# A change to a kernel

A Trainium2 kernel in raw Bass. Each change is traced through the code before it is run; then its result is given, and at the end why.

## The inputs

From the reference program:

~~~python
D_MODEL = 1024
BATCH = 1
SEQ = 256
DEPTH = 1
SSM_D_INNER = D_MODEL
SSM_HEAD_DIM = 64
SSM_HEADS = SSM_D_INNER // SSM_HEAD_DIM
SSM_GROUPS = 4
SSM_D_STATE = 128
SSM_CONV = 4
SSM_CHUNK = 128
SSM_CONV_DIM = SSM_D_INNER + 2 * SSM_GROUPS * SSM_D_STATE
SB_HEAD_DIM = 128
SB_HEADS = 4
SB_QBLK = 128
NSA_HEAD_DIM = 64
NSA_Q_HEADS = 8
NSA_KV_HEADS = 2
CMP_STRIDE = 16
CMP_LEN = 2 * CMP_STRIDE
SEL_BLOCK = 64
N_SEL = 8
WINDOW = 512
NSA_QBLK = 32
D_FF = 11 * D_MODEL // 4
FFN_CONV = 3
NORM_EPS = 1e-6
NEG = -1e30
BIG = 1e30
IN_SPLIT_SIZES = (SSM_D_INNER, SSM_CONV_DIM, SSM_HEADS, 3 * SB_HEADS * SB_HEAD_DIM,
                  NSA_Q_HEADS * NSA_HEAD_DIM, 6 * NSA_KV_HEADS * NSA_HEAD_DIM, 3 * NSA_Q_HEADS, 3 * D_MODEL)
D_IN = sum(IN_SPLIT_SIZES)
DIFF_HEADS = 4
DIFF_HEAD_DIM = 64
DIFF_WIDTH = DIFF_HEADS * 2 * DIFF_HEAD_DIM
FOX_HEADS = 8
FOX_HEAD_DIM = 64
FOX_WIDTH = FOX_HEADS * FOX_HEAD_DIM
MIX_WIDTH = DIFF_WIDTH + FOX_WIDTH
D_FF_2 = 4 * D_MODEL
def setup_inputs(seed=0):
    out = dict(first_inputs(seed))
    for name, value in second_inputs(seed + 1).items():
        if name != "x":
            out[name + "_2"] = value
    return out
def setup_inputs(seed=0):
    import zlib
    import numpy as np
    out = dict(_drawn_inputs(seed))
    spreads = {}
    factors = {'ssm_conv_b': 4.544,
     'ssm_norm': 3.914,
     'cmp_pos_k': 64.0,
     'cmp_pos_v': 30.805,
     'post_mix_norm': 2.853,
     'pre_ffn_norm': 3.006,
     'ffn_conv_b': 13.972,
     'post_ffn_norm': 13.892,
     'b_f_2': 44.312,
     'lam_q1_2': 200.0,
     'lam_k1_2': 3.288,
     'lam_q2_2': 22.4,
     'cmp_w1_k': 3.688,
     'cmp_w2_k': 3.757,
     'ln_attn_pre_2': 3.599,
     'lam_k2_2': 8.0,
     'subln_g_2': 23.929,
     'ln_attn_post_2': 15.787,
     'ln_mlp_pre_2': 5.159,
     'ln_mlp_post_2': 18.785}
    for name, (base, spread) in spreads.items():
        noise = np.random.default_rng([zlib.crc32(name.encode()), seed]).standard_normal(out[name].shape)
        drawn = base * np.exp(spread * noise) if base else spread * noise
        out[name] = __import__('jax').numpy.asarray(drawn.astype(out[name].dtype))
    for name, factor in factors.items():
        out[name] = (out[name] * factor).astype(out[name].dtype)
    return out
~~~

## The kernel

This version passes the check below. Parts that the changes do not touch are left out, as marked.

~~~python
import math
from contextlib import ExitStack
import numpy as np
import concourse.bass as bass
from concourse import mybir
F32 = mybir.dt.float32
F32R = mybir.dt.float32r
ALU = mybir.AluOpType
ACT = mybir.ActivationFunctionType
AX = mybir.AxisListType
T, D, P = 256, 1024, 128
KC = D // P
# ... lines 13 to 15 left out
SSM_H, SB_H, NSA_H, CMP_N = 16, 4, 8, 15
# ... lines 17 to 21 left out
SLOPES = [2.0 ** (-8.0 * (h + 1) / NSA_H) for h in range(NSA_H)]
UNITS = ([("sbq", i) for i in range(2)] + [("sbk", i) for i in range(2)] + [("sbv", i) for i in range(2)]
# ... lines 24 to 26 left out
U_FFN1 = len(UNITS)
U_FFN1_END = U_FFN1 + UP1 + DOWN1
UNITS2 = ([(n, i) for i in range(2) for n in ("dq", "dk", "dv")]
          + [(n, i) for i in range(2) for n in ("fq", "fk", "fv")] + [("wo2", i) for i in range(4)])
U_FFN2 = U_FFN1_END + len(UNITS2)
# ... lines 32 to 34 left out
BANK, _uses = {}, [0, 0, 0]
for _n, _name in enumerate(UNITS):
    BANK[_name] = (_n % 3, _uses[_n % 3])
    _uses[_n % 3] += 1
FFN1_BANK0 = list(_uses)
# ... lines 40 to 42 left out
    BANK[_name] = (_n % 3, _uses[_n % 3])
    _uses[_n % 3] += 1
FFN2_BANK0 = list(_uses)
# ... lines 46 to 76 left out
    for tb in range(2):
# ... lines 78 to 99 left out
def program(nc, stream, params, consts, cmpw, x_in, out):
    ctx = ExitStack()
    with ctx:
        sems = {}
        def S(name):
            if name not in sems:
                sems[name] = ctx.enter_context(nc.semaphore(name))
            return sems[name]
# ... lines 108 to 119 left out
        area = sb("area", [P, 58 * 256])
# ... lines 121 to 124 left out
        scratch = nc.dram_tensor("t5_rows", (4, P, 384), F32, kind="Internal").ap()
# ... lines 126 to 128 left out
        po = pb("po", [P, 512])
        def V(kib, *dims):
            n = int(np.prod(dims))
            o = int(kib * 256)
            ap = area[:, o:o + n]
            if len(dims) == 1:
                return ap
            names = "abcd"[:len(dims)]
            return ap.rearrange(f"p ({' '.join(names)}) -> p {' '.join(names)}",
                                **dict(zip(names[1:], dims[1:])))
# ... lines 139 to 148 left out
        def prm_(name):
            o, w = PCOLS[name]
            return prm[:, o:o + w]
# ... lines 152 to 154 left out
        ident, ones, gt, le = cst_("ident"), cst_("ones"), cst_("gt"), cst_("le")
# ... lines 156 to 158 left out
        x_tok, sq = V(0, 2, D), V(8, KC, T)
# ... lines 160 to 164 left out
        xbc = V(36, 16, T)
        xc = [V(52, 2, T), V(54, 2, T)]
        xs_tok, xdt = V(0, 2, D), V(8, 2, D)
# ... lines 168 to 170 left out
        kk, cm, vv = V(52, 2, T), V(54, 2, T), V(56, 2, T)
# ... lines 172 to 180 left out
        yT, sqy = V(20, KC, T), V(28, KC, T)
        sq_ffn = V(36, KC, T)
        fx, facc, fg, fu = V(0, 2, T), V(4, 2, T), V(8, T), V(10, 2, T)
        upd = [V(16, T), V(17, T)]
        dq, dk, dv = V(0, 4, T), V(4, 4, T), V(8, 2, 512)
        fq, fk, fv = V(12, 4, T), V(16, 4, T), V(20, 2, 512)
        t5 = V(44, 4, 384)
        sm2 = [V(30, 2, 384), V(33, 2, 384)]
        pr2 = [V(36, 2, 384), V(39, 2, 384)]
# ... lines 190 to 197 stand in the diff
        small40 = small(2, 40)
        dtx, dt_, dta = small(2, 16), small(2, 16), small(2, 16)
# ... lines 200 to 215 left out
        class Order:
            def __init__(self, eng, name):
                self.eng, self.sem, self.n = eng, S(name), 0
            def did(self, ins):
                ins.then_inc(self.sem, 1)
                self.n = self.n + 1
            def sync(self):
                self.eng.wait_ge(self.sem, self.n)
# ... lines 224 to 233 left out
        def claim(pe, region, name):
            k = USE[region].index(name)
            if k:
                pe.wait_ge(S(f"{region}_read"), k)
        def written(ins, region):
            ins.then_inc(S(f"{region}_written"), 1)
        def await_psum(eng, region, name):
            eng.wait_ge(S(f"{region}_written"), USE[region].index(name) + 1)
        def read(ins, region):
            ins.then_inc(S(f"{region}_read"), 1)
# ... lines 244 to 250 left out
        def _(sp):
# ... lines 252 to 275 left out
            out_rows = out.rearrange("b (tb p) d -> (b p) tb d", p=P)
# ... lines 277 to 279 left out
                sp.dma_start(out_rows[:, :, cols], x_tok[:, :, cols]).then_inc(S("out_stored"), 16)
# ... lines 281 to 286 stand in the diff
                    gp.wait_ge(S("acc_copied"), 4 if n == 3 else 8)
                else:
                    for i in range(4):
# ... lines 290 to 296 stand in the diff
                if i:
                    gp.wait_ge(S("conv_odd"), i)
                blk = 2 * i + 1
                for s_ in (1, 2, 3):
# ... lines 301 to 307 stand in the diff
                                           ALU.mult))
# ... lines 309 to 324 stand in the diff
                else:
                    gp.wait_ge(S("T_written"), USE["T"].index(f"seg{g - 1}") + 1)
# ... lines 327 to 332 stand in the diff
                await_value(gp, ("br", n))
                G.did(gp.tensor_tensor(m_[:, 0, :], m_[:, 0, :], m_[:, 1, :], ALU.add))
# ... lines 335 to 341 stand in the diff
                    gp.wait_ge(S("tap_product"), c * 2 + s_)
                    if s_ == 2:
                        gp.wait_ge(S("value_tap1"), c + 1)
                    gp.tensor_tensor(facc[:, 1, s_:T], facc[:, 1, s_:T], tap[:, s_ - 1, 0:T - s_], ALU.add)\
                        .then_inc(S("value_tap1" if s_ == 1 else "value_taps"), 1)
            value_taps(0)
            await_read(gp, "O", "t5")
# ... lines 349 to 361 stand in the diff
                elif j >= 2:
                    gp.wait_ge(S("S_written"), USE["S"].index(f"f{j - 2}") + 1)
# ... lines 364 to 370 stand in the diff
            def unit_ready(u):
# ... lines 372 to 402 left out
            def run_unit(name, gate=None):
                u = UIDX[name]
                b, n = BANK[name]
                unit_ready(u)
                bank_free(b, n)
                if name[0] in ("sbv", "vv", "z", "dv", "fv"):
                    unit_a(u % SLOTS, b)
                else:
# ... lines 411 to 426 stand in the diff
                written(pe.matmul(po[:, 256:512], ones, dgr[:, :, :], start=True, stop=True), "O")
            def operand_gate(n):
                def gate(k):
# ... lines 430 to 436 stand in the diff
                    bank_free(b[j][0], b[j][1])
                for k in range(KC):
                    gate(k)
                    for j in range(2):
                        slot = (u + j) % SLOTS
                        for nb in range(2):
                            mm = three_acc(pj[b[j][0]][:, nb * T:(nb + 1) * T], slot, k * 256 + nb * P, k,
# ... lines 444 to 457 stand in the diff
                return pe.matmul(o_, w_lo[:, slot, c:c + P], a_hi[:, k, :], start=False, stop=last,
                                 skip_group_check=True)
            pe.wait_ge(S("base_loaded"), 16)
            claim(pe, "S", "x")
            for tb in range(2):
                pe.wait_ge(S(f"x_loaded{tb}"), 16)
# ... lines 464 to 484 left out
            def narrow_turn(use, n):
                claim(pe, "O", use)
                await_read(pe, "O", "dt" if n == 40 else "flog")
                for tb in range(2):
                    mm = transpose(po[:, tb * 64:tb * 64 + n], narrow[0:n, tb * P:(tb + 1) * P])
                written(mm, "O")
# ... lines 491 to 497 left out
            def sb_later(p):
                claim(pe, "T", f"sb{p}")
                pe.wait_ge(S("sb_lk_ready"), p + 1)
                for hh in range(2):
                    pe.matmul(pt[:, hh, 0:256], gt, sb_lk[p][:, hh, 0:256], start=True, stop=True)
                    pe.matmul(pt[:, hh, 128:256], ones, sb_lk[p][:, hh, 256:384], start=False, stop=True,
                              skip_group_check=True)
                    mm = pe.matmul(pt[:, hh, 256:384], gt, sb_lk[p][:, hh, 256:384], start=True, stop=True)
                written(mm, "T")
            def sb_apply(p):
                claim(pe, "O", f"sb{p}")
                pe.wait_ge(S("sb_w_ready"), p + 1)
                for hh in range(2):
                    h = 2 * p + hh
# ... lines 512 to 518 stand in the diff
                run_unit(n)
            for n in (("sbq", 0), ("sbq", 1), ("sbk", 0), ("sbk", 1)):
                await_value(pe, n)
            sb_scores(0)
            run_unit(("xbc", 1))
# ... lines 524 to 530 left out
            run_unit(("xbc", 3))
            sb_apply(1)
            for i in range(4, 8):
                run_unit(("xbc", i))
# ... lines 535 to 543 stand in the diff
                for m in range(4):
                    blk = (q % 2) * 4 + m
                    mm = transpose((ps, pt)[q // 2][:, q % 2, m * P:(m + 1) * P],
                                   xbc[:, blk, (q // 2) * P:(q // 2 + 1) * P])
# ... lines 548 to 556 stand in the diff
            written(mm, "T")
            for g in range(4):
                mm = pe.matmul(ps[:, 0, g * P:(g + 1) * P], xbc[:, 8 + g, P:T], xbc[:, 12 + g, P:T],
                               start=True, stop=True)
            written(mm, "S")
# ... lines 562 to 639 left out
            def nsa_scores(r):
                j, b = r // 2, r % 2
                claim(pe, "S", f"n{r}")
                if r == 0:
                    await_value(pe, ("kk", 0))
# ... lines 645 to 701 left out
                pe.wait_ge(S("mix_hi"), k + 1)
                pe.wait_ge(S("mix_lo"), k + 1)
# ... lines 704 to 712 stand in the diff
            def block_out(nb):
                return acc[nb // 2][:, (nb % 2) * T:(nb % 2 + 1) * T]
            def down(slot, chunk, first=False):
                for kc in range(2):
                    for nb in range(8):
                        mm = three_acc(block_out(nb), slot, kc * D + nb * P, chunk + kc,
                                       first and kc == 0 and nb % 2 == 0, False)
                mm.then_inc(S("unit_done"), 1)
            def last_down(slot, chunk, n):
                for nb in range(8):
                    for kc in range(2):
# ... lines 724 to 739 stand in the diff
            def hidden_ready(n):
                pe.wait_ge(S("u_hi"), n)
                pe.wait_ge(S("u_lo"), n)
            def ffn1_step(i, odd, first=False):
                u = i * 3 + (u0 - 1)
# ... lines 745 to 755 left out
                ffn1_step(j * 2 + 2, False)
# ... lines 757 to 763 stand in the diff
            run_unit(("dv", 0))
            narrow_turn("flog_tok", 8)
            def d_scores(h):
                claim(pe, "S", f"d{h}")
                if h == 0:
                    pe.wait_ge(S("acc_copied"), 4)
                if h % 2 == 0:
                    await_value(pe, ("dq", h // 2))
                    await_value(pe, ("dk", h // 2))
# ... lines 773 to 869 left out
            def up2(u, slot, b, n, gate=None):
                unit_ready(u)
# ... lines 872 to 878 stand in the diff
                unit_ready(u)
                hidden_ready(i + (UP1 + 1))
                down(slot, chunk, first)
            def ffn2_step(i, m, q, first=False):
                up2(i * 2 + (v0 - 2), (v0 - 2 + 2 * q) % 3, q, m + FFN2_BANK0[q])
# ... lines 884 to 901 left out
        def _(act):
            A = Order(act, "act_order")
            def split(base, m=0):
# ... lines 905 to 908 left out
                act.activation(w_hi[:, slot, :], w_raw[:, slot, :], ACT.Copy).then_inc(S("w_hi_done"), 1)
            ahead_of = [0]
            def ahead(name_or_u):
                u = UIDX[name_or_u] if isinstance(name_or_u, tuple) else name_or_u
                while ahead_of[0] <= min(u + 2, N_UNITS - 1):
                    split(ahead_of[0])
                    ahead_of[0] += 1
                return u
            def token_major(name, dst):
# ... lines 918 to 920 left out
                for tb in range(2):
                    ins = act.activation(dst[:, tb, :], pj[b][:, tb * 256:(tb + 1) * 256], ACT.Copy,
                                         scale=rcol[:, tb:tb + 1])
                ins.then_inc(S(f"pj_read{b}"), 1)
            def operand(n, gname, sq_t):
                g = prm_(gname)
                for k in range(KC):
                    act.wait_ge(S("x_ready"), KC * n + k + 1)
                    act.activation(a_hi[:, k, :], xT[:, k, :], ACT.Copy, scale=g[:, k:k + 1]).then_inc(S("opnd_hi"), 1)
                    act.activation(sq_t[:, k, :], xT[:, k, :], ACT.Square).then_inc(S("sq_ready"), 1)
            def root(n):
                await_psum(act, "O", f"norm{n}")
# ... lines 933 to 945 left out
            def conv_first(i):
                ahead(("xbc", i))
                await_value(act, ("xbc", i))
                for m in range(2):
                    blk = 2 * i + m
                    act.activation(xbc[:, blk, :], xc[i % 2][:, m, :], ACT.Identity,
                                   bias=prm_("cb")[:, blk:blk + 1], scale=prm_("cw")[:, 48 + blk:49 + blk])\
# ... lines 953 to 959 stand in the diff
                A.did(act.activation(sb_l[p], ps[:, :, 0:384], ACT.Abs))
                A.sync()
                A.did(act.activation(sb_ls[p], sb_l[p], ACT.Exp, scale=-1.0))
# ... lines 963 to 978 left out
            conv_first(2)
            sb_hi(0)
            sb_exp(1)
            conv_first(3)
# ... lines 983 to 996 stand in the diff
            act.wait_ge(S("dtx_ready"), 1)
            A.did(act.activation(dt_e, dtx, ACT.Abs))
            A.sync()
            A.did(act.activation(dt_e, dt_e, ACT.Exp, scale=-1.0))
            A.sync()
            act.activation(dt_e, dt_e, ACT.Ln, bias=1.0).then_inc(S("dte_ready"), 1)
            act.activation(gate, small40[:, :, 16:40], ACT.Tanh, scale=0.5).then_inc(S("gate_tanh"), 1)
            for q in range(4):
                if q % 2 == 0:
                    await_psum(act, "ST"[q // 2], "xs")
                act.activation(xs_tok[:, q // 2, (q % 2) * 512:(q % 2 + 1) * 512], (ps, pt)[q // 2][:, q % 2, :],
                               ACT.Copy).then_inc(S("xs_tok_ready"), 1)
# ... lines 1009 to 1011 left out
            for g in range(2):
                for half in range(2):
                    act.activation(ck[half * 64:half * 64 + 64, :, g, :], cm[g * 64:g * 64 + 64, :, half:T:2],
                                   ACT.Copy).then_inc(S("ck_ready"), 1)
# ... lines 1016 to 1031 left out
            act.activation(hid_t[0:64, :, 0:30], po[0:64, 0:128].rearrange("p (v x) -> p v x", v=2)[:, :, 0:30],
                           ACT.Tanh, scale=0.5).then_inc(S("hid_tanh"), 1)
# ... lines 1034 to 1039 left out
            for b in set(BANK[("z", i)][0] for i in range(4)):
                act.wait_ge(S(f"pj_read{b}"), max(BANK[("z", i)][1] for i in range(4) if BANK[("z", i)][0] == b) + 1)
# ... lines 1042 to 1053 left out
            act.activation(ry, ssy, ACT.Sqrt, bias=eps_t, scale=1.0 / 256).then_inc(S("y_root"), 1)
            def gm_tanh(i):
# ... lines 1056 to 1058 left out
                act.activation(pair, pair, ACT.Tanh, scale=0.5).then_inc(S("gm_tanh"), 1)
# ... lines 1060 to 1062 left out
            for k in range(KC):
                if k % 4 == 0:
                    await_psum(act, "ST"[k // 4], "yt")
                act.activation(a_hi[:, 8 + k, :], (ps, pt)[k // 4][:, (k // 2) % 2, (k % 2) * T:(k % 2 + 1) * T],
                               ACT.Copy, scale=nw[:, k:k + 1]).then_inc(S("y_hi"), 1)
# ... lines 1068 to 1077 left out
            def nsa_out_hi(j):
                await_psum(act, "O", f"n{j}")
                act.activation(a_hi[:, 20 + j, :], po[:, (j % 2) * T:(j % 2 + 1) * T], ACT.Copy).then_inc(S("y_hi"), 1)
# ... lines 1081 to 1089 left out
            for n in range(8):
                ahead(("br", n))
                act.wait_ge(S("mixed_ready"), n + 1)
                act.activation(a_hi[:, n, :], mixt[n % 2][:, 0, :], ACT.Copy, scale=0.5).then_inc(S("mix_hi"), 1)
            def out_units(tag, n):
                warm_root()
                for i in range(4):
# ... lines 1097 to 1099 left out
                    for m in range(2):
                        act.activation(sqy[:, 2 * i + m, :], pj[b][:, m * T:(m + 1) * T], ACT.Square)\
                           .then_inc(S("sq_ready"), 1)
# ... lines 1103 to 1119 left out
            def up1_taps(c, b, n, first=False):
                act.wait_ge(S(f"pj_read{b}"), n + 1)
                for m in range(2):
                    act.activation(facc[:, m, :], fx[:, m, :], ACT.Identity,
                                   bias=prm[:, bass.ds(c + (fb + m * UP1), 1)],
                                   scale=prm[:, bass.ds(c + (fw + 4 * UP1 + m * UP1), 1)])\
# ... lines 1126 to 1128 left out
                for s_ in (1, 2):
                    act.activation(tap[:, s_ - 1, :], fx[:, 1, :], ACT.Copy,
                                   scale=prm[:, bass.ds(c + (fw + (2 - s_) * 2 * UP1 + UP1), 1)])\
# ... lines 1132 to 1138 left out
            u0 = U_FFN1
# ... lines 1140 to 1193 left out
            def f_out_hi(j):
                await_psum(act, "O", f"f{j}")
                act.activation(a_hi[:, 12 + j, :], po[:, 0:T], ACT.Copy).then_inc(S("mix2_hi"), 1)
# ... lines 1197 to 1233 left out
            act.activation(a_hi[:, 8:12, :], odn, ACT.Copy, scale=1.0 - LAMBDA_INIT).then_inc(S("odn_hi"), 1)
# ... lines 1235 to 1239 left out
            def up2_hi(i, chunk):
                act.wait_ge(S("fu_ready"), i + (UP1 + 1))
                act.activation(a_hi[:, chunk:chunk + 2, :], fu, ACT.Copy).then_inc(S("u_hi"), 1)
            v0 = U_FFN2
# ... lines 1244 to 1258 left out
            for tb in range(2):
                act.activation(x_tok[:, tb, 0:512], (ps, pt)[tb][:, 0, :], ACT.Copy).then_inc(S("out_ready0"), 1)
            act.wait_ge(S("out_turned"), 2)
            act.activation(x_tok[:, 0, 512:1024], ps[:, 1, :], ACT.Copy).then_inc(S("out_ready1"), 1)
        @block.vector
        def _(dve):
# ... lines 1265 to 1271 left out
            def ahead(name_or_u):
                u = UIDX[name_or_u] if isinstance(name_or_u, tuple) else name_or_u
                while ahead_of[0] <= min(u + 2, N_UNITS - 1):
                    split(ahead_of[0])
                    ahead_of[0] += 1
                return u
            def tt(o_, a, b, op):
                return dve.tensor_tensor(o_, a, b, op)
# ... lines 1280 to 1284 left out
            def channel_major(name, dst, scale=None):
# ... lines 1286 to 1288 left out
                ins = tt(dst, two(pj[b]), rbc2, ALU.mult) if scale is None \
                    else stt(dst, two(pj[b]), scale, rbc2, ALU.mult, ALU.mult)
                ins.then_inc(S(f"pj_read{b}"), 1)
            def operand_lo(n, gname, k):
                g = prm_(gname)
# ... lines 1294 to 1300 stand in the diff
                dve.tensor_scalar(dgr[:, 0, :], ident, rcol[:, 0:1], None, ALU.mult)
                dve.tensor_scalar(dgr[:, 1, :], ident, rcol[:, 1:2], None, ALU.mult).then_inc(S("diag_ready"), 1)
                await_psum(dve, "O", f"rbc{n}")
                read(dve.tensor_copy(rbc[:, :], po[:, 256:512]), "O")
                await_read(dve, "O", f"rbc{n}")
# ... lines 1306 to 1312 left out
            read(dve.memset(hid, 0.0), "S")
# ... lines 1314 to 1320 stand in the diff
                channel_major(("sbk", i), sbk[:, 2 * i:2 * i + 2, :])
# ... lines 1322 to 1328 stand in the diff
                    dve.wait_ge(S("conv_tap3"), 2 * (i - 1))
                    dve.wait_ge(S("conv_odd"), i - 1)
                channel_major(("xbc", i), xc[i % 2])
                await_value(dve, ("xbc", i))
# ... lines 1333 to 1335 left out
                for s_ in (1, 2, 3):
                    blk = 2 * i
                    c = (3 - s_) * 16 + blk
                    ins = stt(xbc[:, blk, s_:T], xc[i % 2][:, 0, 0:T - s_], prm_("cw")[:, c:c + 1], xbc[:, blk, s_:T],
                              ALU.mult, ALU.add)
                    if s_ == 3:
                        ins.then_inc(S("conv_even"), 1)
# ... lines 1343 to 1383 left out
            await_read(dve, "O", "dt_tok")
# ... lines 1385 to 1395 left out
            for q in range(4):
                dve.wait_ge(S("xs_tok_ready"), q + 1)
                ins = tt(xdt[:, q // 2, (q % 2) * 512:(q % 2 + 1) * 512].rearrange("p (h c) -> p h c", h=8),
# ... lines 1399 to 1416 left out
            def ssm_out(g):
                await_psum(dve, "O", f"y{g}")
                dve.wait_ge(S("xd_ready"), 1)
# ... lines 1420 to 1442 left out
            for v in range(2):
                ins = stt(hid[0:64, v, :].rearrange("p (g n) -> p g n", g=2)[:, :, 0:15],
# ... lines 1445 to 1458 left out
            for hb in range(2):
                ins = tt(cmp_e[:, :, hb * 64:(hb + 1) * 64], ps[:, hb, 0:128].rearrange("p (t x) -> p t x", t=2),
# ... lines 1461 to 1477 left out
            tt(ce, ce, crc.unsqueeze(2).to_broadcast([P, 16, 16]), ALU.mult).then_inc(S("cmp_p_ready"), 1)
# ... lines 1479 to 1496 left out
            for k in range(KC):
                dve.wait_ge(S("y_hi"), 4 + (k | 1) + 1)
                ins = stt(a_lo[:, 8 + k, :], (ps, pt)[k // 4][:, (k // 2) % 2, (k % 2) * T:(k % 2 + 1) * T],
# ... lines 1500 to 1512 left out
            def scale_probs(idx, p_):
                for t in range(2):
                    cols = slice(0, 128) if t == 0 else slice(128, 384)
                    for hb in range(2):
                        c = t * 2 + hb
                        ins = dve.tensor_scalar(p_[idx % 2][:, hb, cols], p_[idx % 2][:, hb, cols],
                                                rcp[idx % 2][:, c:c + 1], None, ALU.mult)
                ins.then_inc(S("probs_ready"), 1)
            def nsa_soft(r):
                j = r // 2
                await_psum(dve, "S", f"n{r}")
                for hb in range(2):
                    ins = stt(sm[r % 2][:, hb, :], cst_("alibi"), SLOPES[hb * 4 + j], ps[:, hb, 0:384], ALU.mult, ALU.add)
# ... lines 1526 to 1555 left out
            for n in range(8):
# ... lines 1557 to 1561 left out
                stt(m_[:, 0, :], gm[n], 1.0, pj[b][:, 0:T], ALU.add, ALU.mult).then_inc(S("br_ssm_read"), 1)
                stt(m_[:, 1, :], gm[8 + n], 1.0, pj[b][:, T:2 * T], ALU.add, ALU.mult).then_inc(S(f"pj_read{b}"), 1)
                stt(m_[:, 2, :], gm[16 + n], 1.0, ps[:, n % 2, 0:T], ALU.add, ALU.mult).then_inc(S("br_nsa_read"), 1)
# ... lines 1565 to 1568 left out
            def post(n, gname, ready, nxt=None):
# ... lines 1570 to 1573 left out
                for k in range(KC):
                    if k >= 2:
                        dve.wait_ge(S("y_scaled"), 6 * (n // 2) + k - 1)
                    stt(xT[:, k, :], upd[k] if k < 2 else yT[:, k, :], g[:, k:k + 1], xT[:, k, :], ALU.mult, ALU.add)\
                        .then_inc(S(ready), 1)
                    if nxt and k:
                        operand_lo(nxt[0], nxt[1], k - 1)
                if nxt:
# ... lines 1582 to 1593 stand in the diff
                tt(fx, two(pj[b]), rbc2, ALU.mult).then_inc(S(f"pj_read{b}"), 1)
            def up1_taps(c):
                dve.wait_ge(S("gate_tap2"), c + 1)
                for s_ in (1, 2):
# ... lines 1598 to 1610 left out
            u0 = U_FFN1
# ... lines 1612 to 1631 left out
            ffn1_step(2, False)
            with dve.Fori(1, DOWN1 // 2) as j:
# ... lines 1634 to 1647 stand in the diff
            o2 = PCOLS["ws2"][0]
            tt(ws_lo[:, 0:64], prm[:, o2:o2 + 64], ws_hi[:, 0:64].bitcast(F32), ALU.subtract)\
                .then_inc(S("ws_ready"), 1)
            lv = prm_("lam").rearrange("p (a b d) -> p a b d", a=2, b=2)
            lt_ = lamt.rearrange("p (a d) -> p a d", a=2)
# ... lines 1653 to 1660 stand in the diff
            dve.wait_ge(S("lam_exp"), 1)
            V_.did(stt(lamv[:, 4:5], lamv[:, 2:3], LAMBDA_INIT, lamv[:, 3:4], ALU.add, ALU.subtract))
            V_.sync()
            V_.did(dve.tensor_scalar(lamv[:, 5:6], lamv[:, 4:5], -1.0, None, ALU.mult))
            V_.sync()
            V_.did(stt(lamv[:, 6:7], lamv[:, 4:5], 1.0, lamv[:, 5:6], ALU.max, ALU.max))
# ... lines 1667 to 1671 left out
            ahead(("dv", 0))
            await_read(dve, "O", "flog_tok")
# ... lines 1674 to 1680 stand in the diff
            def d_probs(h):
                idx = 8 + h
# ... lines 1683 to 1693 left out
                for t, cols in enumerate(halves):
                    ins = stt(p_[:, 0, cols], p_[:, 1, cols], r_[:, 2 * t + 1:2 * t + 2], p_[:, 0, cols],
                              ALU.mult, ALU.add)
                ins.then_inc(S("probs_ready"), 1)
# ... lines 1698 to 1751 left out
            for q in range(2):
                ins = stt(odn[:, 2 * q:2 * q + 2, :], od[:, 2 * q:2 * q + 2, :], prm_("subln"),
                          ps[:, q, :].rearrange("p (a t) -> p a t", a=2), ALU.mult, ALU.mult)
                if q == 0:
                    ins.then_inc(S("odn_ready"), 1)
# ... lines 1757 to 1759 left out
            stt(a_lo[:, 8:12, :], odn, 1.0 - LAMBDA_INIT, a_hi[:, 8:12, :].bitcast(F32), ALU.mult, ALU.subtract)\
                .then_inc(S("odn_lo"), 1)
# ... lines 1762 to 1773 stand in the diff
                dve.wait_ge(S(f"pj_read{b}"), n + 1)
# ... lines 1775 to 1779 left out
            v0 = U_FFN2
# ... lines 1781 to 1784 left out
            def ffn2_step(i, m, q, first=False):
# ... lines 1786 to 1789 left out
                split(v0 + 1 + 2 * q, m * 2)
            ffn2_step(2, 0, 2, first=True)
            with dve.Fori(1, UP2 // 3) as m:
# ... lines 1793 to 1800 stand in the diff
            dve.tensor_copy(x_tok[:, 1, 512:1024], pt[:, 1, :]).then_inc(S("out_ready1"), 1)
def pack(v):
    def cols(w, c, n=256):
        return w[:, c:c + n].reshape(KC, P, n).transpose(1, 0, 2).reshape(P, KC * n)
# ... lines 1805 to 1848 left out
    def spread(a):
        return a.reshape(-1, P).T
# ... lines 1851 to 1879 left out
~~~

## The check

Each version is built for the chip and then run in the instruction-level simulator with its race detector on. The run must end, and the outputs must be finite and agree with the reference within bounds. A version can fail by a data race, a semaphore race, a deadlock, NaN or inf, wrong values, a read of memory that it has not written, or a refusal by the build. The simulator fills memory that was never written with NaN and refuses most reads of bytes that still belong to an earlier tile. The race detector takes semaphore waits and drains, with what follows from them, as order. Queue order serves between TensorE's matmuls and transposes, except in the row-tile case below; on another engine it does not order a compute instruction's write after an earlier compute instruction's read, whatever the distance. It also counts as data races, when nothing orders them, two engines on one PSUM bank and 32-partition quadrant, reads included; two matmuls from different row tiles of one tiling mode into one bank and quadrant; and two Pool instructions in which different Q7 cores both read or both write the same 16 partitions, the cores being counted from each operand's start partition. A wait on an engine's compute instruction covers its earlier compute instructions. Most reads of SBUF or PSUM bytes last written under another tensor's name are refused, padding included.

## Change 1, to the kernel above

~~~diff
--- before.py
+++ after.py
@@ -190,8 +190,9 @@
         ptr2 = [V(24, 2, 384), V(27, 2, 384)]
         od, odsq, dg8, odn = V(50, 4, T), V(0, 4, T), V(4, 8, P), V(0, 4, T)
         lfle = [V(54, 2, 2, P), V(56, 2, 2, P)]
-        t5_sb, narrow = V(12, 384), V(56, T)
-        tap, conv_tap = V(14, 2, T), V(57, T)
+        t5_sb, narrow = V(12, 384), V(12, T)
+        tap, conv_tap, conv_tap0 = V(14, 2, T), V(57, T), V(56, T)
+        ssq, ssq_last = V(18, T), V(19, T)
         y_tok = x_tok
         rt, rcol, eps_t, warm = small(2), small(2), small(1), small(1)
         dgr = sb("dgr", [P, 2, P])
@@ -281,6 +282,15 @@
             sp.wait_ge(S("out_stored"), 32)
         @block.gpsimd
         def _(gp):
+            G = Order(gp, "pool_order")
+            def sum_squares(n, sq_t):
+                for k in range(1, 6):
+                    gp.wait_ge(S("sq_ready"), KC * n + k + 1)
+                    ins = gp.tensor_tensor(ssq, sq_t[:, 0, :] if k == 1 else ssq, sq_t[:, k, :], ALU.add)
+                    if k < 5:
+                        G.did(ins)
+                        G.sync()
+                ins.then_inc(S("ssq_ready"), 1)
             def scale_y(n):
                 await_read(gp, "O", f"rbc{n}")
                 if n in (3, 7):
@@ -290,7 +300,6 @@
                         await_value(gp, ("wo" if n == 1 else "wo2", i))
                 for k in range(2, KC):
                     gp.tensor_tensor(yT[:, k, :], yT[:, k, :], rbc[:, :], ALU.mult).then_inc(S("y_scaled"), 1)
-            G = Order(gp, "pool_order")
             def conv_odd(i):
                 await_value(gp, ("xbc", i))
                 gp.wait_ge(S("conv_tap3"), 2 * i + 2)
@@ -301,7 +310,7 @@
                     c = (3 - s_) * 16 + blk
                     if s_ == 3:
                         gp.wait_ge(S("tap3_product"), i + 1)
-                        gp.tensor_tensor(xbc[:, blk, s_:T], xbc[:, blk, s_:T], narrow[:, 0:T - s_], ALU.add)\
+                        gp.tensor_tensor(xbc[:, blk, s_:T], xbc[:, blk, s_:T], conv_tap0[:, 0:T - s_], ALU.add)\
                             .then_inc(S("conv_odd"), 1)
                         continue
                     G.did(gp.tensor_scalar(conv_tap, xc[i % 2][:, 1, :], prm_("cw")[:, c:c + 1], None,
@@ -309,16 +318,12 @@
                     G.sync()
                     G.did(gp.tensor_tensor(xbc[:, blk, s_:T], xbc[:, blk, s_:T], conv_tap[:, 0:T - s_], ALU.add))
                     G.sync()
+            sum_squares(0, sq)
             gp.wait_ge(S("prm_loaded"), 16)
             for i in range(8):
                 conv_odd(i)
             await_psum(gp, "O", "sb1")
             gp.dma_start(cmp_w1, cmpw.rearrange("v p c e -> p v c e")).then_inc(S("cmpw_loaded"), 16)
-            gp.wait_ge(S("xs_tok_ready"), 4)
-            gp.tensor_tensor(xs_tok.rearrange("p t (h c) -> p t h c", h=SSM_H),
-                             xs_tok.rearrange("p t (h c) -> p t h c", h=SSM_H),
-                             prm_("ssm_d").unsqueeze(1).unsqueeze(3).to_broadcast([P, 2, SSM_H, 64]),
-                             ALU.mult).then_inc(S("xd_ready"), 1)
             for g in range(4):
                 if g == 0:
                     gp.wait_ge(S("dta_ready"), 1)
@@ -327,6 +332,12 @@
                 gp.tensor_tensor(gdt, gt.unsqueeze(1).unsqueeze(1).to_broadcast([P, 2, 4, P]),
                                  dta[:, :, 4 * g:4 * g + 4].unsqueeze(3).to_broadcast([P, 2, 4, P]),
                                  ALU.mult).then_inc(S("gdt_ready"), 1)
+                if g == 0:
+                    gp.wait_ge(S("xs_tok_ready"), 4)
+                    gp.tensor_tensor(xs_tok.rearrange("p t (h c) -> p t h c", h=SSM_H),
+                                 xs_tok.rearrange("p t (h c) -> p t h c", h=SSM_H),
+                                 prm_("ssm_d").unsqueeze(1).unsqueeze(3).to_broadcast([P, 2, SSM_H, 64]),
+                                 ALU.mult).then_inc(S("xd_ready"), 1)
             for n in range(8):
                 m_ = mixt[n % 2]
                 gp.wait_ge(S("br_ssm_read"), n + 1)
@@ -335,7 +346,9 @@
                 G.sync()
                 gp.wait_ge(S("br_nsa_read"), n + 1)
                 gp.tensor_tensor(m_[:, 0, :], m_[:, 0, :], m_[:, 2, :], ALU.add).then_inc(S("mixed_ready"), 1)
+            sum_squares(1, sqy)
             scale_y(1)
+            sum_squares(2, sq_ffn)
             def value_taps(c):
                 gp.wait_ge(S("value_tap2"), c + 1)
                 for s_ in (1, 2):
@@ -349,13 +362,14 @@
             gp.dma_start(scratch, t5_sb[0:4, :].unsqueeze(1).to_broadcast([4, P, 384])).then_inc(S("t5_scratch"), 16)
             with gp.Fori(1, UP1) as c:
                 value_taps(c)
+            sum_squares(3, sqy)
+            scale_y(3)
+            sum_squares(4, sq_ffn)
             gp.wait_ge(S("t5_scratch"), 16)
-            for h in range(4):
-                gp.dma_start(t5[:, h, 128:384], bass.AP(scratch.tensor, h * P * 384 + 127, [[383, P], [1, 256]]))\
-                  .then_inc(S("t5_ready"), 16)
-                gp.dma_start(t5[:, h, 0:128], bass.AP(scratch.tensor, h * P * 384 + 255, [[383, P], [1, 128]]))\
-                  .then_inc(S("t5_ready"), 16)
-            scale_y(3)
+            gp.dma_start(t5[:, :, 128:384], bass.AP(scratch.tensor, 127, [[383, P], [P * 384, 4], [1, 256]]))\
+              .then_inc(S("t5_ready"), 16)
+            gp.dma_start(t5[:, :, 0:128], bass.AP(scratch.tensor, 255, [[383, P], [P * 384, 4], [1, 128]]))\
+              .then_inc(S("t5_ready"), 16)
             for j in range(4):
                 if j == 0:
                     gp.wait_ge(S("lf_ready"), 1)
@@ -364,7 +378,10 @@
                 gp.tensor_tensor(lfle[j % 2], le.unsqueeze(1).unsqueeze(1).to_broadcast([P, 2, 2, P]),
                                  lf[:, :, 2 * j:2 * j + 2].unsqueeze(3).to_broadcast([P, 2, 2, P]),
                                  ALU.mult).then_inc(S("lfle_ready"), 1)
+            sum_squares(5, sqy)
             scale_y(5)
+            sum_squares(6, sq_ffn)
+            sum_squares(7, sqy)
             scale_y(7)
         @block.tensor
         def _(pe):
@@ -411,16 +428,14 @@
                     unit_b(u % SLOTS, b, 8 if name[0] == "wo2" else 0, gate)
             def transpose(out_, in_):
                 return pe.transpose(out_, in_, ident[0:in_.shape[0], 0:in_.shape[0]])
-            def stat(n, sq_t, *chunks):
-                for k in chunks:
-                    if k == 0:
-                        claim(pe, "O", f"norm{n}")
-                    pe.wait_ge(S("sq_ready"), KC * n + k + 1)
+            def stat(n):
+                claim(pe, "O", f"norm{n}")
+                for part, (tile, ready) in enumerate(((ssq, "ssq_ready"), (ssq_last, "ssq_last_ready"))):
+                    pe.wait_ge(S(ready), n + 1)
                     for tb in range(2):
-                        mm = pe.matmul(po[:, tb:tb + 1], sq_t[:, k, tb * P:(tb + 1) * P], ones[:, 0:1],
-                                       start=(k == 0 and tb == 0), stop=(k == KC - 1), skip_group_check=True)
-                    if k == KC - 1:
-                        written(mm, "O")
+                        mm = pe.matmul(po[:, tb:tb + 1], tile[:, tb * P:(tb + 1) * P], ones[:, 0:1],
+                                       start=(part == 0 and tb == 0), stop=(part == 1), skip_group_check=True)
+                written(mm, "O")
             def spread(n):
                 claim(pe, "O", f"rbc{n}")
                 pe.wait_ge(S("diag_ready"), n + 1)
@@ -430,7 +445,7 @@
                     pe.wait_ge(S("opnd_hi"), KC * n + k + 1)
                     pe.wait_ge(S("opnd_lo"), KC * n + k + 1)
                 return gate
-            def first_pair(n, sq_t, u, b):
+            def first_pair(n, u, b):
                 gate = operand_gate(n // 2)
                 for j in range(2):
                     unit_ready(u + j)
@@ -444,14 +459,9 @@
                                            k == 0 and nb == 0, k == KC - 1)
                         if k == KC - 1:
                             mm.then_inc(S("unit_done"), 1)
-                        if k == KC - 1 and j == 0:
-                            spread(n)
-                    if k == 3:
-                        stat(n, sq_t, 0, 1, 2, 3)
-                    elif k == 4:
-                        stat(n, sq_t, 4, 5)
-                    elif k == 5:
-                        stat(n, sq_t, 6, 7)
+                    if k == 6:
+                        stat(n)
+                spread(n)
             def three_acc(o_, slot, c, k, first, last):
                 pe.matmul(o_, w_hi[:, slot, c:c + P], a_hi[:, k, :], start=first, stop=False, skip_group_check=True)
                 pe.matmul(o_, w_hi[:, slot, c:c + P], a_lo[:, k, :], start=False, stop=False, skip_group_check=True)
@@ -512,7 +522,7 @@
                     mm = weigh(po[:, hh * T:(hh + 1) * T], sbv[:, 0, h * P:(h + 1) * P],
                                sbv[:, 1, h * P:(h + 1) * P], sb_w[p][:, hh, :])
                 written(mm, "O")
-            stat(0, sq, *range(KC))
+            stat(0)
             spread(0)
             run_unit(("sbq", 0), operand_gate(0))
             for n in (("sbq", 1), ("sbk", 0), ("sbk", 1), ("sbv", 0), ("sbv", 1), ("xbc", 0)):
@@ -535,9 +545,7 @@
             claim(pe, "O", "dt")
             pe.wait_ge(S("ws_ready"), 1)
             narrow_products(40)
-            run_unit(("kk", 0))
-            narrow_turn("dt_tok", 40)
-            pe.wait_ge(S("xbc_silu"), 4)
+            pe.wait_ge(S("xbc_silu"), 2)
             claim(pe, "S", "xs")
             claim(pe, "T", "xs")
             for q in range(4):
@@ -548,9 +556,12 @@
                 if q == 1:
                     written(mm, "S")
             written(mm, "T")
+            run_unit(("kk", 0))
+            narrow_turn("dt_tok", 40)
             run_unit(("kv", 0))
             claim(pe, "T", "cb")
             claim(pe, "S", "cb")
+            pe.wait_ge(S("xbc_silu"), 4)
             for g in range(4):
                 mm = pe.matmul(pt[:, g // 2, (g % 2) * T:(g % 2 + 1) * T], xbc[:, 8 + g, 0:P], xbc[:, 12 + g, :],
                                start=True, stop=True)
@@ -704,9 +715,7 @@
             def out_products(tag, n, gate=None):
                 for i in range(4):
                     run_unit((tag, i), gate if i == 0 else None)
-                    if i:
-                        stat(n, sqy, 2 * i - 2, 2 * i - 1)
-                stat(n, sqy, 6, 7)
+                stat(n)
                 spread(n)
             out_products("wo", 1, mixed_gate)
             acc = [ps[:, 0, :], ps[:, 1, :], pt[:, 0, :], pt[:, 1, :]]
@@ -724,16 +733,14 @@
                         mm = three_acc(block_out(nb), slot, kc * D + nb * P, chunk + kc, False, kc == 1)
                     if nb % 2:
                         mm.then_inc(S("unit_done" if nb == 7 else "acc_bank_done"), 1)
-                    if nb in (5, 7):
-                        stat(n, sqy, nb - 5, nb - 4)
-                stat(n, sqy, 4, 5, 6, 7)
+                stat(n)
                 spread(n)
             def up1(u, slot, parity, n, gate=None):
                 unit_ready(u)
                 bank_free(parity, n)
                 unit_b(slot, parity, 0, gate)
             u0 = U_FFN1
-            first_pair(2, sq_ffn, u0, ((0, FFN1_BANK0[0]), (1, FFN1_BANK0[1])))
+            first_pair(2, u0, ((0, FFN1_BANK0[0]), (1, FFN1_BANK0[1])))
             claim(pe, "O", "t5")
             o = PCOLS["rel"][0]
             written(pe.matmul(po[0:4, 0:384], prm[0:33, o:o + 4], cst_("onehot")[0:33, :], start=True, stop=True), "O")
@@ -757,7 +764,7 @@
             unit_ready(U_FFN1_END - 1)
             hidden_ready(UP1)
             last_down((U_FFN1_END - 1) % 3, 8, 3)
-            first_pair(4, sq_ffn, U_FFN1_END, (BANK[("dq", 0)], BANK[("dk", 0)]))
+            first_pair(4, U_FFN1_END, (BANK[("dq", 0)], BANK[("dk", 0)]))
             claim(pe, "O", "flog")
             pe.wait_ge(S("ws_ready"), 2)
             narrow_products(8)
@@ -872,7 +879,7 @@
                 bank_free(b, n)
                 unit_b(slot, b, 0, gate)
             v0 = U_FFN2
-            first_pair(6, sq_ffn, v0, ((0, FFN2_BANK0[0]), (1, FFN2_BANK0[1])))
+            first_pair(6, v0, ((0, FFN2_BANK0[0]), (1, FFN2_BANK0[1])))
             await_read(pe, "S", "odn")
             await_read(pe, "T", "f3")
             def down2(u, slot, i, chunk, first=False):
@@ -953,7 +960,7 @@
                        .then_inc(S("conv_tap3"), 1)
                 if i:
                     act.wait_ge(S("conv_odd"), i)
-                act.activation(narrow, xc[i % 2][:, 1, :], ACT.Copy, scale=prm_("cw")[:, blk:blk + 1])\
+                act.activation(conv_tap0, xc[i % 2][:, 1, :], ACT.Copy, scale=prm_("cw")[:, blk:blk + 1])\
                    .then_inc(S("tap3_product"), 1)
             def sb_logs(p):
                 await_psum(act, "S", f"sb{p}")
@@ -983,14 +990,20 @@
             sb_hi(1)
             o = PCOLS["ws1"][0]
             act.activation(ws_hi, prm[:, o:o + 320], ACT.Copy).then_inc(S("ws_hi"), 1)
-            for i in range(4, 8):
-                conv_first(i)
-            ahead(("kk", 0))
-            for q in range(4):
+            def silu(q):
                 act.wait_ge(S("conv_even"), 2 * (q + 1))
                 act.wait_ge(S("conv_odd"), 2 * (q + 1))
                 act.activation(xbc[:, 4 * q:4 * q + 4, :], xbc[:, 4 * q:4 * q + 4, :], ACT.Silu)\
                    .then_inc(S("xbc_silu"), 1)
+            conv_first(4)
+            conv_first(5)
+            silu(0)
+            silu(1)
+            conv_first(6)
+            conv_first(7)
+            silu(2)
+            ahead(("kk", 0))
+            silu(3)
             await_psum(act, "O", "dt_tok")
             read(act.activation(small40, po[:, 0:128].rearrange("p (b x) -> p b x", b=2)[:, :, 0:40], ACT.Copy), "O")
             act.activation(ea, prm_("a_log"), ACT.Exp).then_inc(S("ea_ready"), 1)
@@ -1294,7 +1307,11 @@
                 dve.wait_ge(S("opnd_hi"), KC * n + k + 1)
                 stt(a_lo[:, k, :], xT[:, k, :], g[:, k:k + 1], a_hi[:, k, :].bitcast(F32), ALU.mult,
                     ALU.subtract).then_inc(S("opnd_lo"), 1)
-            def norm_tail(n):
+            def norm_tail(n, sq_t, before_root=None):
+                dve.wait_ge(S("sq_ready"), KC * (n + 1))
+                tt(ssq_last, sq_t[:, 6, :], sq_t[:, 7, :], ALU.add).then_inc(S("ssq_last_ready"), 1)
+                if before_root:
+                    before_root()
                 await_read(dve, "O", f"norm{n}")
                 V_.did(dve.reciprocal(rcol, rt))
                 V_.sync()
@@ -1314,7 +1331,7 @@
             read(dve.memset(hid_t, 0.0), "T")
             for k in range(KC):
                 operand_lo(0, "g_mix1", k)
-            norm_tail(0)
+            norm_tail(0, sq)
             for i in range(2):
                 channel_major(("sbq", i), sbq[:, 2 * i:2 * i + 2, :], 128.0 ** -0.5)
             for i in range(2):
@@ -1322,7 +1339,6 @@
             ahead(("sbv", 1))
             def narrow_out(use, n):
                 await_psum(dve, "O", use)
-                dve.wait_ge(S("conv_odd"), 8)
                 read(tt(narrow[0:n, :], po[0:n, 0:T], rbc[0:n, :], ALU.mult), "O")
             def conv(i):
                 if i >= 2:
@@ -1582,12 +1598,11 @@
                     operand_lo(nxt[0], nxt[1], KC - 1)
             for i in range(4):
                 ahead(("wo", i))
-            norm_tail(1)
+            norm_tail(1, sqy)
             for i in range(4):
                 await_value(dve, ("wo", i))
             post(1, "g_postmix1", "x_ready", (1, "g_ffn1"))
-            ahead(U_FFN1)
-            norm_tail(2)
+            norm_tail(2, sq_ffn, lambda: ahead(U_FFN1))
             fw = PCOLS["fw"][0]
             def up1_out(b, u_done):
                 dve.wait_ge(S("unit_done"), u_done)
@@ -1634,14 +1649,14 @@
                 ffn1_step(j * 2 + 1, True)
                 ffn1_step(j * 2 + 2, False)
             ahead_of[0] = U_FFN1_END + 1
-            def acc_copy(n):
-                for q in range(4):
+            def acc_copy(n, *banks):
+                for q in banks:
                     dve.wait_ge(S("sq_ready"), KC * n + 2 * q + 2)
                     dve.tensor_copy(yT[:, 2 * q:2 * q + 2, :], (ps, pt)[q // 2][:, q % 2, :]
                                     .rearrange("p (a t) -> p a t", a=2)).then_inc(S("acc_copied"), 1)
             ahead(U_FFN1_END - 1)
-            acc_copy(3)
-            norm_tail(3)
+            acc_copy(3, 0, 1, 2)
+            norm_tail(3, sqy, lambda: acc_copy(3, 3))
             dve.wait_ge(S("acc_copied"), 4)
             post(3, "g_postffn1", "x_ready", (2, "g_mix2"))
             dve.wait_ge(S("ws_hi"), 2)
@@ -1653,8 +1668,7 @@
             V_.did(tt(lt_, lv[:, :, 0, :], lv[:, :, 1, :], ALU.mult))
             V_.sync()
             dve.tensor_reduce(lamv[:, 0:2], lt_, AX.X, ALU.add).then_inc(S("lam_sums"), 1)
-            ahead(("dq", 0))
-            norm_tail(4)
+            norm_tail(4, sq_ffn, lambda: ahead(("dq", 0)))
             channel_major(("dq", 0), dq[:, 0:2, :], 64.0 ** -0.5)
             channel_major(("dk", 0), dk[:, 0:2, :])
             narrow_out("flog", 8)
@@ -1674,7 +1688,7 @@
             tt(fl, fl, prm_("b_f").unsqueeze(1).to_broadcast([P, 2, 8]), ALU.add).then_inc(S("flx_ready"), 1)
             def d_soft(h):
                 await_psum(dve, "S", f"d{h}")
-                dve.wait_ge(S("t5_ready"), 8 * 16)
+                dve.wait_ge(S("t5_ready"), 2 * 16)
                 read(tt(sm2[h % 2], ps[:, :, 0:384], t5[:, h, :].unsqueeze(1).to_broadcast([P, 2, 384]), ALU.add), "S")
                 await_read(dve, "S", f"d{h}")
                 maxima(8 + h, sm2)
@@ -1762,12 +1776,11 @@
             f_out_lo(3)
             for i in range(4):
                 ahead(("wo2", i))
-            norm_tail(5)
+            norm_tail(5, sqy)
             for i in range(4):
                 await_value(dve, ("wo2", i))
             post(5, "g_postmix2", "x_ready", (3, "g_ffn2"))
-            ahead(U_FFN2)
-            norm_tail(6)
+            norm_tail(6, sq_ffn, lambda: ahead(U_FFN2))
             def up2_out(n, b, u_done):
                 dve.wait_ge(S("unit_done"), u_done)
                 tt(fx, two(pj[b]), rbc2, ALU.mult).then_inc(S(f"pj_read{b}"), 1)
@@ -1793,8 +1806,8 @@
                 for q in range(3):
                     ffn2_step(m * 3 + q, m, q)
             ffn2_step(UP2 - 1, UP2 // 3, 0)
-            acc_copy(7)
-            norm_tail(7)
+            acc_copy(7, 0, 1, 2)
+            norm_tail(7, sqy, lambda: acc_copy(7, 3))
             dve.wait_ge(S("acc_copied"), 8)
             post(7, "g_postffn2", "x_final")
             dve.wait_ge(S("out_turned"), 2)
~~~

### Trace

1. Hunks, in order.
- Names: `narrow` moves from V(56,T) to V(12,T). `conv_tap0` takes V(56,T). `ssq` is V(18,T) and `ssq_last` is V(19,T).
- Pool: `G` is created earlier. `sum_squares(n, sq_t)` is added for n = 0..7 (waits on `sq_ready`, increments `ssq_ready`). conv_odd reads `conv_tap0`. The `xd_ready` product moves behind the first `gdt`. `scale_y(3)` and `sum_squares(3)`, `sum_squares(4)` now precede the wait on `t5_scratch`. Eight t5 DMAs become two.
- PE: `stat` uses two partial sums instead of eight chunks. first_pair, out_products and last_down call it once. The xs transposes move ahead of `kk` and wait for `xbc_silu` 2; a wait for 4 follows before cb.
- ACT: `conv_tap0` is written instead of `narrow`. silu is interleaved with conv_first(4..7).
- DVE: norm_tail writes `ssq_last`. narrow_out loses its wait on conv_odd 8. acc_copy is split into banks 0-2 and bank 3. d_soft waits for `t5_ready` 2*16.

2. Layout, in units of T = 256 floats inside one tensor `area`: fx 0-2, facc 4-6, fg 8, fu 10-12, tap 14-16, upd 16 and 17, yT 20-28, sqy 28-36, sq_ffn 36-44. `t5_sb = V(12, 384)` covers 12-13.5 and `narrow` now covers 12-13. fq is 12-16, fk is 16-20, xdt is 8-16. Lines 160 to 164 and some other tiles are left out.

3. Do ssq and ssq_last cover the sum? k = 1 adds chunks 0 and 1 after `sq_ready` reaches 8n+2. k = 2 to 5 add up to chunk 5, each behind `G.sync()`. DVE adds chunks 6 and 7 after 8(n+1). PE starts with part 0, tb 0 and accumulates part 1; column 1's bit was cleared by the first start, so its first product overwrites, as the Trainium skill says of PSUM flags. All eight chunks are counted once.

4. Is ssq overwritten before PE reads it? sum_squares(1) waits for `sq_ready` 10, which ACT raises after a wo unit, itself far behind stat(0) and the use of rbc. For n = 6 to 7 the same path runs through the down products. fk at 16-20 is read by PE for the f heads before wo2, and `sq_ready` 42 follows wo2. The later fk writes use rbc from norm 4, so they follow stat(4). These orders hold.

5. Can the new Pool order deadlock? For n = 3, DVE copies banks 0-2, waits for `sq_ready` 32, writes ssq_last, copies bank 3, then awaits norm3. PE's stat(3) needs `ssq_ready` 4 and `ssq_last_ready` 4, neither of which needs norm3. scale_y(3) comes after sum_squares(3) on Pool. No cycle appears.

6. t5 DMA shapes: destination [128, 4, 256] and source [[383,128],[49152,4],[1,256]] at 127. Within one h the last element is 127 + 127·383 + 255 = 49023, below 49152; the second DMA ends at 255 + 48641 + 127 = 49023. Partition is dim 0 on the SBUF side. Two full increments give 32, which is what d_soft waits for, so a partial count cannot pass.

7. silu: q covers blocks 4q..4q+3, written by conv 2q and 2q+1, and it waits for `conv_even` and `conv_odd` 2(q+1). silu(1) needs 4, reachable before conv_first(6). The xs transposes use blocks 0-7, so `xbc_silu` 2 is enough; cb uses 8-15 and waits for 4.

8. narrow_out("dt") lost conv_odd 8. narrow no longer shares bytes with conv_tap0, so that reason is gone. Does kk (V(52), the bytes of xc[0]) still follow conv_odd(6)? The DVE lines that write kk are left out, as are those of channel_major. ACT's `ahead(("kk", 0))` comes after conv_first(7), which waits for conv_odd 7, and a DVE weight split waiting on it would order kk. This stays open on hidden lines and is not charged.

9. narrow at V(12) in the dt phase: PE turns narrow into dt_tok before dt can exist, and xdt is scaled by dt, so the xdt write follows. That overlap is ordered.

10. narrow at V(12) in the flog phase: who last used unit 12? t5_sb did. Before the FFN1 loop Pool issues
`gp.dma_start(scratch, t5_sb[0:4, :]...).then_inc(S("t5_scratch"), 16)`.
This DMA reads partitions 0-3, floats 3072 to 3455. Its end is marked by `t5_scratch` reaching 16. DVE's `narrow_out("flog", 8)` writes `narrow[0:n, :]`, partitions 0-7, floats 3072 to 3327. The two share four partitions by 256 floats.

11. Does DVE have the DMA's completion behind it at that write? The only printed wait is `gp.wait_ge(S("t5_scratch"), 16)`. Pool's new order is: value_taps loop, sum_squares(3), scale_y(3), sum_squares(4), then that wait. DVE, before narrow_out("flog"), takes `y_scaled` from scale_y(3) in post(3), then norm4, which PE forms after `ssq_ready` 5, then dq, dk and O "flog". Each Pool increment in that list is issued before the wait, so none carries the DMA. After the wait Pool only issues the t5 DMAs and then waits for `lf_ready`, which itself depends on flog. DVE waits for `t5_ready` only in d_soft, after the flog write.

12. Could issue order or elapsed FFN time close it? The Trainium skill states that the ordering available for a DMA is its completion semaphore. An instruction later on the issuing Pool queue is therefore no proof that the DMA has read its source. Before the change the Pool wait stood ahead of scale_y(3), so `y_scaled` carried it to DVE, and narrow lay at unit 56 besides. Both protections are gone. In practice the DMA ends long before, so the values would be right, yet no semaphore path orders the read before the write. Left-out lines could hold another t5_scratch wait; none is printed.

13. Remaining: fq at 12 comes still later, after narrow; lfle at 54-58 no longer overlaps narrow. The moved `xd_ready` product still has its `xs_tok_ready` 4 wait, and ssm_out still waits for `xd_ready`. No further fault appears.

14. Weighing: the flog write to V(12) against the scratch DMA's read of t5_sb lacks order on every schedule in the printed lines. The kk question of step 8 is only possible, and is a race as well. The forecast is a data race in SBUF, on t5_sb against narrow.

Verdict before the run: it fails with a data race (chance of passing: 14 in 100).

### Result

The version failed with a data race.

~~~text
RaceCondition: Single-core race (core 0)
WRITE(area) without proper synchronization with prior op READ(area) that updates t5_scratch to 16, but this WRITE only waited on t5_scratch >= 0. The prior op is SDMA packets on SWDGE queue 0 (qPoolDynamic) engines 0,1,2,3 (#1 on engine 0).
Prior Instruction I-336 :  PL DMACopy wait:S[O_read]>=21 out=[dt.float32@t5_rows_set:[[384, 512], [1, 1], [1, 384]]] in=[dt.float32@area_set+3072:[[14848, 4], [0, 128], [1, 384]]] queue=qPoolDynamic mode=Copy oob_is_err=True cce_op=AluOpType.bypass single_packet=False ant_dge_precooked=False  update:S[t5_scratch]+=16
Current Instruction I-8320 : DVE TensorTensor wait:S[O_written]>=26 out=[dt.float32@area_set+3072:[[14848, 8], [1, 256]]] in=[dt.float32@po_set:[[512, 8], [1, 256]], dt.float32@rbc_set:[[256, 8], [1, 256]]] op=AluOpType.mult  update:S[O_read]++1
~~~

## Trying a fix

Steps 10 to 12 found this. I-336 is the scratch DMA reading `t5_sb` at area+3072; I-8320 is the DVE's `narrow` write there, with `t5_scratch` unawaited. The DVE needs that count of 16 before the write; waiting there keeps Pool's new order and `narrow`'s place.

~~~diff
--- before.py
+++ after.py
@@ -1672,4 +1672,5 @@
             channel_major(("dq", 0), dq[:, 0:2, :], 64.0 ** -0.5)
             channel_major(("dk", 0), dk[:, 0:2, :])
+            dve.wait_ge(S("t5_scratch"), 16)
             narrow_out("flog", 8)
             dve.wait_ge(S("lam_exp"), 1)
~~~

The full count of 16 marks the end of the DMA's reads, so the DVE's write, and its later `fq` writes over unit 12, follow them. Pool issues this DMA before its FFN1 loop and needs nothing of flog for it, so no cycle arises; only this DMA is printed as raising `t5_scratch`. The remaining risk is a later race that this one hid, around `ssq` or the reordered t5 loads, or a count on a left-out line. Chance of passing: 85 in 100.

The patched version passed the check.

The pass confirms that DVE's wait orders `narrow`'s write after the DMA; the patched version was not run on a chip. The patch cures the fault and gives up only the overlap of that DMA with DVE's flog write and what follows. Pool's `t5_scratch` wait, put back ahead of `scale_y(3)`, is another place, untested. The forecast's "later `fq` writes" by DVE rest on left-out lines.

## Why change 1 failed

The rule is the Trainium skill's on DMA: the order that a kernel has for a transfer is its completion semaphore at the full count, and a place later on the same queue or engine is not a substitute for that wait; here Pool's compute increments issued ahead of its wait for `t5_scratch` show nothing of the transfer.

In the passing kernel `narrow` lay at unit 56, off these bytes, and the Pool wait stood ahead of `scale_y(3)`, whose `y_scaled` DVE takes in `post(3)`.

On a chip nothing guarantees the order either; most of the first feed-forward block lies between, so damage is improbable, but no run shows it (not run).

The trace in hindsight. The forecast was right. Steps 10 and 11 decided it: the overlap of `t5_sb` and `narrow`, then the absence of a `t5_scratch` wait on DVE's path. Step 6's t5 arithmetic holds: 127 + 127·383 + 255 = 49023, and 255 + 48641 + 127 is the same. Step 8's open question, on `kk` over the bytes of `xc[0]`, rested on left-out lines; the patched version passed without a change there, so the check finds no race in it. Step 12's doubt about unseen waits is settled by "only waited on t5_scratch >= 0". Step 9's order for `xdt` was argued from dataflow and is likewise not contradicted by that pass.

To carry over. When a tile is moved onto bytes that a DMA reads or writes, check that the new writer is ordered after that DMA's completion, for instance by its engine's wait, itself or through an increment issued after such a wait, for that DMA's completion semaphore at its full count, especially if the same change moves that wait later.
